# Scratch placement for the ScalarE sum-of-squares passes over PSUM banks in the post-norm junctions

A Trainium2 kernel in raw Bass, reviewed for correctness before it was run.

## The reference

~~~python
import jax, jax.numpy as jnp
from jax import lax
import numpy as np
D_MODEL = 1024
BATCH = 1
SEQ = 256
DEPTH = 2
CHUNK = 64
Q_BLOCK = 128
EPS = 1e-6
N_HEADS = 6
NOPE_DIM = 128
ROPE_DIM = 64
V_DIM = 128
Q_LORA = 384
KV_LORA = 256
ROPE_THETA = 10000.0
ATTN_WIDTH = N_HEADS * V_DIM
POOL_WINDOWS = (2, 4, 8, 16)
N_POOL_GROUPS = len(POOL_WINDOWS)
POOL_GROUP_DIM = 64
POOL_WIDTH = N_POOL_GROUPS * POOL_GROUP_DIM
MIX_WIDTH = ATTN_WIDTH + POOL_WIDTH
IN_COLS = Q_LORA + KV_LORA + ROPE_DIM + POOL_WIDTH
D_FF = 2816
N_EXPERTS = 8
TOP_K = 2
D_FF_EXPERT = 3584
N_DENSE = (DEPTH + 1) // 2
N_MOE = DEPTH // 2
kernel_name = "hybrid_mla_pool_moe_sandwich"
def rms_norm(x, g):
    xf = x.astype(jnp.float32)
    y = xf * lax.rsqrt(jnp.mean(xf * xf, axis=-1, keepdims=True) + EPS)
    return (y * g.astype(jnp.float32)).astype(x.dtype)
def rope_tables(seq):
    inv = 1.0 / (ROPE_THETA ** (jnp.arange(0, ROPE_DIM, 2, dtype=jnp.float32) / ROPE_DIM))
    ang = jnp.arange(seq, dtype=jnp.float32)[:, None] * inv[None, :]
    return jnp.cos(ang), jnp.sin(ang)
def apply_rope(x, cos, sin):
    x1, x2 = jnp.split(x.astype(jnp.float32), 2, axis=-1)
    return jnp.concatenate([x1 * cos - x2 * sin, x2 * cos + x1 * sin], axis=-1).astype(x.dtype)
def chunk_causal_mla(q_nope, q_rope, k_nope, k_rope, v):
    seq = q_nope.shape[1]
    scale = (NOPE_DIM + ROPE_DIM) ** -0.5
    outs = []
    for blk in range(seq // Q_BLOCK):
        q0, q1 = blk * Q_BLOCK, (blk + 1) * Q_BLOCK
        s = (jnp.einsum('bqhd,bkhd->bhqk', q_nope[:, q0:q1], k_nope[:, :q1])
             + jnp.einsum('bqhr,bkr->bhqk', q_rope[:, q0:q1], k_rope[:, :q1])).astype(jnp.float32) * scale
        q_chunk = jnp.arange(q0, q1) // CHUNK
        k_chunk = jnp.arange(q1) // CHUNK
        mask = k_chunk[None, :] <= q_chunk[:, None]
        s = jnp.where(mask[None, None], s, -jnp.inf)
        p = jax.nn.softmax(s, axis=-1).astype(v.dtype)
        outs.append(jnp.einsum('bhqk,bkhd->bqhd', p, v[:, :q1]))
    return jnp.concatenate(outs, axis=1)
def multiscale_pool(u, w, scale):
    b, seq, _ = u.shape
    ug = u.reshape(b, seq, N_POOL_GROUPS, POOL_GROUP_DIM)
    cs = jnp.cumsum(ug.astype(jnp.float32), axis=1)
    cs = jnp.pad(cs, ((0, 0), (1, 0), (0, 0), (0, 0)))
    t = jnp.arange(seq)
    pooled = []
    for g, win in enumerate(POOL_WINDOWS):
        start = jnp.maximum(t + 1 - win, 0)
        sums = cs[:, 1:, g] - jnp.take(cs[:, :, g], start, axis=1)
        cnt = (t + 1 - start).astype(jnp.float32)
        pooled.append(sums / cnt[None, :, None])
    pooled = jnp.stack(pooled, axis=2).astype(u.dtype) - ug
    y = jnp.einsum('bsgc,gcd->bsgd', pooled, w)
    return y.reshape(b, seq, POOL_WIDTH) * scale
def swiglu(h, w_gate, w_up, w_down):
    return (jax.nn.silu(h @ w_gate) * (h @ w_up)) @ w_down
def moe_swiglu(h, w_router, w_gate, w_up, w_down):
    logits = jnp.einsum('bsd,de->bse', h, w_router).astype(jnp.float32)
    top_val, top_idx = lax.top_k(logits, TOP_K)
    gates = jax.nn.softmax(top_val, axis=-1)
    combine = jnp.sum(jax.nn.one_hot(top_idx, N_EXPERTS, dtype=jnp.float32) * gates[..., None],
                      axis=-2).astype(h.dtype)
    out = jnp.zeros_like(h)
    for e in range(N_EXPERTS):
        out = out + combine[..., e:e + 1] * swiglu(h, w_gate[e], w_up[e], w_down[e])
    return out
def setup_inputs(seed: int = 0) -> dict:
    key = jax.random.key(seed)
    ks = iter(jax.random.split(key, 32))
    f32 = jnp.float32
    def w(shape, fan_in):
        return jax.random.normal(next(ks), shape, f32) * (fan_in ** -0.5)
    def gain(shape):
        return 1.0 + 0.05 * jax.random.normal(next(ks), shape, f32)
    return {
        "x": jax.random.normal(next(ks), (BATCH, SEQ, D_MODEL), f32),
        "attn_pre_g": gain((DEPTH, D_MODEL)),
        "attn_post_g": gain((DEPTH, D_MODEL)),
        "ffn_pre_g": gain((DEPTH, D_MODEL)),
        "ffn_post_g": gain((DEPTH, D_MODEL)),
        "w_in": w((DEPTH, D_MODEL, IN_COLS), D_MODEL),
        "q_norm_g": gain((DEPTH, Q_LORA)),
        "kv_norm_g": gain((DEPTH, KV_LORA)),
        "w_uq": w((DEPTH, Q_LORA, N_HEADS, NOPE_DIM + ROPE_DIM), Q_LORA),
        "w_ukv": w((DEPTH, KV_LORA, N_HEADS, NOPE_DIM + V_DIM), KV_LORA),
        "pool_w": w((DEPTH, N_POOL_GROUPS, POOL_GROUP_DIM, POOL_GROUP_DIM), POOL_GROUP_DIM),
        "pool_scale": gain((DEPTH, POOL_WIDTH)),
        "w_out": w((DEPTH, MIX_WIDTH, D_MODEL), MIX_WIDTH),
        "w_gate_d": w((N_DENSE, D_MODEL, D_FF), D_MODEL),
        "w_up_d": w((N_DENSE, D_MODEL, D_FF), D_MODEL),
        "w_down_d": w((N_DENSE, D_FF, D_MODEL), D_FF),
        "w_router": w((N_MOE, D_MODEL, N_EXPERTS), D_MODEL),
        "w_gate_e": w((N_MOE, N_EXPERTS, D_MODEL, D_FF_EXPERT), D_MODEL),
        "w_up_e": w((N_MOE, N_EXPERTS, D_MODEL, D_FF_EXPERT), D_MODEL),
        "w_down_e": w((N_MOE, N_EXPERTS, D_FF_EXPERT, D_MODEL), D_FF_EXPERT),
    }
def reference(x, attn_pre_g, attn_post_g, ffn_pre_g, ffn_post_g, w_in, q_norm_g, kv_norm_g,
              w_uq, w_ukv, pool_w, pool_scale, w_out, w_gate_d, w_up_d, w_down_d,
              w_router, w_gate_e, w_up_e, w_down_e):
    b, seq, _ = x.shape
    cos, sin = rope_tables(seq)
    splits = [Q_LORA, Q_LORA + KV_LORA, Q_LORA + KV_LORA + ROPE_DIM]
    for l in range(DEPTH):
        h = rms_norm(x, attn_pre_g[l])
        z = h @ w_in[l]
        c_q, c_kv, k_rope, u_pool = jnp.split(z, splits, axis=-1)
        q = jnp.einsum('bsc,chd->bshd', rms_norm(c_q, q_norm_g[l]), w_uq[l])
        q_nope, q_rope = q[..., :NOPE_DIM], q[..., NOPE_DIM:]
        kv = jnp.einsum('bsc,chd->bshd', rms_norm(c_kv, kv_norm_g[l]), w_ukv[l])
        k_nope, v = kv[..., :NOPE_DIM], kv[..., NOPE_DIM:]
        q_rope = apply_rope(q_rope, cos[:, None, :], sin[:, None, :])
        k_rope = apply_rope(k_rope, cos, sin)
        a = chunk_causal_mla(q_nope, q_rope, k_nope, k_rope, v).reshape(b, seq, ATTN_WIDTH)
        p = multiscale_pool(u_pool, pool_w[l], pool_scale[l])
        mix = jnp.concatenate([a, p], axis=-1) @ w_out[l]
        x = x + rms_norm(mix, attn_post_g[l])
        h = rms_norm(x, ffn_pre_g[l])
        if l % 2 == 0:
            i = l // 2
            f = swiglu(h, w_gate_d[i], w_up_d[i], w_down_d[i])
        else:
            i = l // 2
            f = moe_swiglu(h, w_router[i], w_gate_e[i], w_up_e[i], w_down_e[i])
        x = x + rms_norm(f, ffn_post_g[l])
    return x
_drawn_inputs = setup_inputs
def setup_inputs(seed=0):
    import zlib
    import numpy as np
    out = dict(_drawn_inputs(seed))
    spreads = {}
    factors = {}
    for name, (base, spread) in spreads.items():
        noise = np.random.default_rng([zlib.crc32(name.encode()), seed]).standard_normal(out[name].shape)
        drawn = base * np.exp(spread * noise) if base else spread * noise
        out[name] = __import__('jax').numpy.asarray(drawn.astype(out[name].dtype))
    for name, factor in factors.items():
        out[name] = (out[name] * factor).astype(out[name].dtype)
    return out
~~~

## The kernel before

This version failed with a data race:

~~~text
RaceCondition: Single-core race (core 0)
WRITE(junk_98) without proper synchronization with prior op WRITE(junk_98) which is Activation instruction #52, but this WRITE is only synchronized with Activation instructions through #49.
Prior Instruction I-591 : ACT Activation wait:S[bank_full6]>=6 out=[dt.bfloat16@junk_98_set:[[1024, 128], [1, 512]], dt.float32@small_69_set+14:[[196, 128], [1, 1]]] in=[dt.float32@bank6_set:[[512, 128], [1, 512]], 0, 0.03125, 0] func=ActivationFunctionType.Square  update:S[squares]++1
Current Instruction I-593 : ACT Activation wait:S[bank_full7]>=6 out=[dt.bfloat16@junk_98_set:[[1024, 128], [1, 512]], dt.float32@small_69_set+32:[[196, 128], [1, 1]]] in=[dt.float32@bank7_set:[[512, 128], [1, 512]], 0, 0.03125, 0] func=ActivationFunctionType.Square  update:S[squares]++1
~~~

Parts that the change does not touch are left out, as marked.

~~~python
import concourse.bass as bass
from concourse import mybir
import numpy as np
P = 128
D = 1024
SEQ = 256
TT = SEQ // P
KD = D // P
DEPTH = 2
CHUNK = 64
EPS = 1e-6
HEADS = 6
NOPE, ROPE, VDIM = 128, 64, 128
QL, KVL = 384, 256
KQ, KKV = QL // P, KVL // P
QK = NOPE + ROPE
KV = NOPE + VDIM
GROUPS, GDIM = 4, 64
WINDOWS = (2, 4, 8, 16)
POOLW = GROUPS * GDIM
IN_COLS = QL + KVL + ROPE + POOLW
HALF_IN = IN_COLS // 2
U0 = QL + KVL + ROPE
THETA = 10000.0
D_FF, D_FFE, EXPERTS = 2816, 3584, 8
FC = 256
KF = FC // P
DCH = D_FF // FC
ECH = D_FFE // FC
SLOTS = P
PASSES = SEQ // SLOTS
HG = 3
KPOS = 3 * P
NEG = -3.0e38
SCALE = float(QK) ** -0.5
BK = 512
SLOT = 2048
RING = 6
WOUT_ORDER = (3, 0, 1, 2)
PIECES = 12
P_IN, P_UQ, P_UKV, P_OUT = 0, (4, 6), (5, 7), 8
# ... lines 42 to 73 left out
JOBS, USES_BEFORE_UNITS = bank_plan()
RAW = 0
HI = RAW + RING * SLOT
LO = HI + RING * SLOT
X = LO + RING * SLOT
H = X + TT * D
GPRE = H + TT * D
GPOST = GPRE + D
ET = GPOST + D
FACC = ET + 2 * KD * SEQ
Y = FACC + TT * D
SG = Y + D
ACTS = SG + FC
AT = ACTS + 2 * FC
PICK = AT + 4 * FC
PICKG = PICK + TT * SLOTS
PGT = PICKG + TT * SLOTS
IDENT = PGT + SEQ
IOTA = IDENT + P
SMALL = IOTA + P
SMALL_N = 196
WORDS = SMALL + SMALL_N
HT = HI
Z = HT + KD * SEQ
CN = Z + TT * IN_COLS
CT = CN + TT * (QL + KVL)
RW = CT + (KQ + KKV) * SEQ
ZR = RW + 2 * KQ * HG * 2 * ROPE
KRT = ZR + TT * 2 * ROPE
TA = KRT + SEQ
TB = TA + SEQ
QT = TB + SEQ
QRT = QT + HEADS * SEQ
KT = QRT + HEADS * SEQ
V = KT + HEADS * SEQ
PR = V + TT * HEADS * VDIM
PTT = PR + HEADS * KPOS
MIXT = PTT + HEADS * KPOS
PL = MIXT + KD * SEQ
PWBD = PL + 2 * SEQ
PSC = PWBD + 2 * P
assert PSC + 2 <= X
BANDS = FACC
CS = BANDS + GROUPS * KPOS
assert CS + SEQ <= Y
MASK = Y
GQ = MASK + KPOS
GKV = GQ + QL
assert GKV + KVL <= SG
TRI = Y
ONES = TRI + P
WR = ONES + P
ROUTED_HT = ET
# ... lines 127 to 152 left out
def encoder_kernel(nc, x_in, attn_pre_g, attn_post_g, ffn_pre_g, ffn_post_g, w_in, q_norm_g, kv_norm_g,
# ... lines 154 to 156 left out
    ALU, ACT, AX = mybir.AluOpType, mybir.ActivationFunctionType, mybir.AxisListType
    ts = bass.ds
    base = (nc.sbuf_base + 63) // 64 * 64
    nc.alloc_sbuf_tensor("arena", [P, WORDS + (base - nc.sbuf_base) // 4], f32)
# ... lines 161 to 210 left out
    hT_route = at("hT_route", ROUTED_HT, [P, KD, SEQ])
    junk = at("junk", PICK, [P, D], mybir.dt.bfloat16)
    cut = [0]
    def col(n):
# ... lines 215 to 218 left out
    NORMS = [(n, t) for n in ("x", "kv", "q", "f") for t in range(TT)]
# ... lines 220 to 234 left out
    bank = [nc.alloc_psum_tensor(f"bank{i}", [P, BK], f32) for i in range(8)]
    S = nc.alloc_semaphore
# ... lines 237 to 258 left out
    eT_part, eT_ready = S("eT_part"), S("eT_ready")
    gap_ready, e2_ready, chosen_ready = S("gap_ready"), S("e2_ready"), S("chosen_ready")
    routed = S("routed")
    gu_full, silu_done, gated = S("gu_full"), S("silu_done"), S("gated")
    tr_full, aT_part, aT_ready = S("tr_full"), S("aT_part"), S("aT_ready")
    pick_ready, pick_gated_ready = S("pick_ready"), S("pick_gated_ready")
    gathered, pgT_full, pgT_ready = S("gathered"), S("pgT_full"), S("pgT_ready")
    y_ready = S("y_ready")
    spread, added = S("spread"), S("added")
    f_ready = S("f_ready")
    def jb(layer, name):
        return bank[JOBS[layer, name][0]]
    def wait_free(layer, name):
        b, _, n = JOBS[layer, name]
        if n:
            nc.tensor.wait_ge(bank_free[b], n)
    def fill(ins, layer, name):
        ins.then_inc(bank_full[JOBS[layer, name][0]], 1)
    def wait_full(eng, layer, name):
        b, n, _ = JOBS[layer, name]
        eng.wait_ge(bank_full[b], n + 1)
    def wait_drained(eng, layer, *names):
        for name in names:
            b, _, n = JOBS[layer, name]
            eng.wait_ge(bank_free[b], n + 1)
    def z_drained(eng, layer, t):
        wait_drained(eng, layer, f"z{t}0", f"z{t}1")
    root_no, square_no = {}, {}
    def drain(ins, layer, name):
        ins.then_inc(bank_free[JOBS[layer, name][0]], 1)
    def bank_k(layer, name, k=4):
        return jb(layer, name)[:, 0:k * P].rearrange("p (k n) -> p k n", k=k)
    def raw_gu(s):
        return raw[:, 2 * s * SLOT:2 * (s + 1) * SLOT].rearrange("p (k w n) -> p k w n", k=KD, w=2)
    def raw_d(s):
        return raw[:, (4 + s) * SLOT:(5 + s) * SLOT]
    def part_gu(t, s, k):
        a = 2 * s * SLOT + k * 2 * FC
        return t[:, a:a + 2 * FC]
    def half_gu(t, s, i):
        a = 2 * s * SLOT + i * SLOT
        return t[:, a:a + SLOT]
    def part_d(t, s, k, n):
        a = (4 + s) * SLOT + k * D + n * BK
        return t[:, a:a + BK]
    def slot(i):
        return raw[:, i * SLOT:(i + 1) * SLOT]
    def f32v(ap):
        return ap.bitcast(f32)
    DU = DCH * TT
    block = nc.Block()
    with block:
        @block.sync
        def _(sp):
            def attention_loads(layer):
                def piece(i, src, shape):
                    s = i % RING
                    dst = slot(s)[:, 0:shape[0] * shape[1]].rearrange("p (k n) -> p k n", k=shape[0])
                    if i >= RING:
                        sp.wait_ge(piece_used, (PIECES - 1) * layer + i - RING + 1)
                    sp.dma_start(dst, src).then_inc(piece_loaded[s], 16)
                for j in range(4):
                    piece(P_IN + j, w_in[layer, 2 * j * P:2 * (j + 1) * P, :].rearrange("(k p) n -> p k n", p=P),
                          (2, IN_COLS))
                for g in range(2):
                    piece(P_UQ[g], w_uq[layer, :, HG * g:HG * (g + 1), :].rearrange("(k p) h n -> p k (h n)", p=P),
                          (KQ, HG * QK))
                    piece(P_UKV[g], w_ukv[layer, :, HG * g:HG * (g + 1), :].rearrange("(k p) h n -> p k (h n)", p=P),
                          (KKV, HG * KV))
                for i, j in enumerate(WOUT_ORDER):
                    piece(P_OUT + i, w_out[layer, 2 * j * P:2 * (j + 1) * P, :].rearrange("(k p) n -> p k n", p=P),
                          (2, D))
            def load_gu(s, gate_w, up_w):
                sp.dma_start(raw_gu(s)[:, :, 0, :], gate_w).then_inc(raw_gu_loaded[s], 16)
                sp.dma_start(raw_gu(s)[:, :, 1, :], up_w).then_inc(raw_gu_loaded[s], 16)
            def load_d(s, down_w):
                sp.dma_start(raw_d(s).rearrange("p (k n) -> p k n", k=KF), down_w).then_inc(raw_d_loaded[s], 16)
            for t in range(TT):
                sp.dma_start(x[:, t, :], x_in[0, t * P:(t + 1) * P, :]).then_inc(x_loaded[t], 16)
            sp.dma_start(ident[:, :], c_ident).then_inc(ident_loaded, 16)
            attention_loads(0)
            def dense_gu(c, s):
                load_gu(s, w_gate_d[0, :, ts(c * FC, FC)].rearrange("(k p) n -> p k n", p=P),
                        w_up_d[0, :, ts(c * FC, FC)].rearrange("(k p) n -> p k n", p=P))
            def dense_d(c, s):
                load_d(s, w_down_d[0, ts(c * FC, FC), :].rearrange("(k p) n -> p k n", p=P))
            for c in range(2):
                sp.wait_ge(piece_used, PIECES - RING + 2 * (c + 1))
                dense_gu(c, c)
            sp.wait_ge(piece_used, PIECES - 1)
            dense_d(0, 0)
            wait_full(sp, 0, "o11")
            dense_d(1, 1)
            def dense_chunk(c, s):
                sp.wait_ge(gu_split, (c - 1) * 2)
                dense_gu(c, s)
                sp.wait_ge(d_split, c - 1)
                dense_d(c, s)
            with sp.Fori(1, DCH // 2) as j:
                for s in range(2):
                    dense_chunk(j * 2 + s, s)
            dense_chunk(DCH - 1, 0)
            sp.wait_ge(gu_split, 2 * DCH)
            sp.wait_ge(d_split, DCH)
            attention_loads(1)
            def expert_gu(e, c, s):
                load_gu(s, w_gate_e[0, ts(e, 1), :, ts(c * FC, FC)].rearrange("a (k p) n -> p (a k) n", p=P),
                        w_up_e[0, ts(e, 1), :, ts(c * FC, FC)].rearrange("a (k p) n -> p (a k) n", p=P))
            def expert_d(e, c, s):
                load_d(s, w_down_e[0, ts(e, 1), ts(c * FC, FC), :].rearrange("a (k p) n -> p (a k) n", p=P))
            def expert_chunk(n, e, c, s):
                sp.wait_ge(gu_split, (n + (DCH - 1)) * 2)
                expert_gu(e, c, s)
                sp.wait_ge(d_split, n + (DCH - 1))
                expert_d(e, c, s)
            for c in range(2):
                sp.wait_ge(piece_used, PIECES - 1 + PIECES - RING + 2 * (c + 1))
                expert_gu(0, c, c)
            sp.wait_ge(piece_used, 2 * (PIECES - 1))
            expert_d(0, 0, 0)
            wait_full(sp, 1, "o11")
            expert_d(0, 1, 1)
            with sp.Fori(1, ECH // 2) as j:
                for s in range(2):
                    expert_chunk(j * 2 + s, 0, j * 2 + s, s)
            with sp.Fori(1, EXPERTS) as e:
                with sp.Fori(0, ECH // 2) as j:
                    for s in range(2):
                        expert_chunk(e * ECH + j * 2 + s, e, j * 2 + s, s)
            sp.wait_ge(routed, 1)
            over = sp.value_load(most_int[0:1, 0:1], min_val=0, max_val=SEQ)
            with sp.If(over > SLOTS):
                with sp.Fori(EXPERTS, 2 * EXPERTS) as e:
                    with sp.Fori(0, ECH // 2) as j:
                        for s in range(2):
                            expert_chunk(e * ECH + j * 2 + s, e - EXPERTS, j * 2 + s, s)
            with sp.Else():
                sp.nop()
            for t in range(TT):
                sp.wait_ge(x_updated, 3 * TT + t + 1)
                sp.dma_start(out[0, t * P:(t + 1) * P, :], x[:, t, :]).then_inc(out_stored, 16)
            sp.wait_ge(out_stored, 16 * TT)
        @block.gpsimd
        def _(pool):
            def gains(dst, src, sem):
                pool.dma_start(dst, src.partition_broadcast(P)).then_inc(sem, 16)
            def swapped(dst, src, last):
                half = ROPE // 2
                nc.gpsimd.tensor_copy(dst[..., 0:ROPE], src)
                nc.gpsimd.tensor_copy(dst[..., ROPE:ROPE + half], src[..., half:ROPE])
                nc.gpsimd.tensor_copy(dst[..., ROPE + half:2 * ROPE], src[..., 0:half]).then_inc(last, 1)
            nc.gpsimd.memset(eps[:, :], EPS).then_inc(pad_ready, 1)
            gains(gpre[:, :], attn_pre_g[0, :], gpre_loaded)
            gains(gq[:, :], q_norm_g[0, :], glow_loaded)
            gains(gkv[:, :], kv_norm_g[0, :], glow_loaded)
            pool.dma_start(bands[:, :, :].rearrange("p g n -> p (g n)"), c_bands[:, 0:GROUPS * KPOS]).then_inc(tables_loaded, 16)
            pool.dma_start(cs[:, :], c_bands[:, GROUPS * KPOS:]).then_inc(tables_loaded, 16)
            pool.dma_start(mask[:, :], c_mask).then_inc(tables_loaded, 16)
            pool.dma_start(iota[:, :], c_iota[:, 0:P]).then_inc(tables_loaded, 16)
            pool.dma_start(rev, c_iota[:, P:]).then_inc(tables_loaded, 16)
            gains(gpost[:, :], attn_post_g[0, :], gpost_loaded)
            for layer in range(DEPTH):
                if layer:
                    pool.wait_ge(d_used, DU)
                    gains(gq[:, :], q_norm_g[1, :], glow_loaded)
                    gains(gkv[:, :], kv_norm_g[1, :], glow_loaded)
                nc.gpsimd.memset(pwbd[:, :, :], 0.0).then_inc(pad_ready, 1)
                pool.wait_ge(pad_ready, layer + 2)
                for g in range(GROUPS):
                    a = (g % 2) * GDIM
                    pool.dma_start(pwbd[a:a + GDIM, g // 2, a:a + GDIM], pool_w[layer, g, :, :]).then_inc(pool_w_loaded, 16)
                pool.dma_start(psc[:, :], pool_scale[layer, :].rearrange("(a p) -> p a", p=P),
                               allow_slow_non_contiguous=True).then_inc(pool_w_loaded, 16)
                if layer == 0:
                    pool.wait_ge(h_ready, TT)
                gains_after = ffn_pre_g[layer, :]
                if layer:
                    pool.wait_ge(h_ready, (2 * layer + 1) * TT)
                gains(gpre[:, :], gains_after, gpre_loaded)
                for t in range(TT):
                    z_drained(pool, layer, t)
                    swapped(zr[:, t, :], z[:, t, QL + KVL:U0], zr_ready)
                    i = P_UQ[t]
                    pool.wait_ge(piece_loaded[i % RING], 16 * (2 * layer + i // RING + 1))
                    w = slot(i % RING)[:, 0:KQ * HG * QK].rearrange("p (kh n) -> p kh n", n=QK)
                    swapped(rw[:, t, :, :, :].rearrange("p k h n -> p (k h) n"), w[:, :, NOPE:QK], rope_w_ready)
                pool.wait_ge(x_updated, (2 * layer + 1) * TT)
                gains(gpost[:, :], ffn_post_g[layer, :], gpost_loaded)
                if layer == 0:
                    pool.wait_ge(h_ready, 2 * TT)
                    gains(gpre[:, :], attn_pre_g[1, :], gpre_loaded)
                    pool.wait_ge(x_updated, 2 * TT)
                    gains(gpost[:, :], attn_post_g[1, :], gpost_loaded)
                else:
                    pool.dma_start(tri[:, :], c_rank[:, 0:P]).then_inc(rank_tables_loaded, 16)
                    pool.dma_start(ones[:, :], c_rank[:, P:]).then_inc(rank_tables_loaded, 16)
                    pool.dma_start(wr[:, :, :], w_router[0, :, :].rearrange("(k p) e -> p k e", p=P)).then_inc(rank_tables_loaded, 16)
        @block.scalar
        def _(act):
            copy, activation = nc.scalar.copy, nc.scalar.activation
            def square(src, width, dst, name):
                square_no[name] = len(square_no) + 1
                activation(junk[:, 0:src.free_size()], src, ACT.Square, scale=float(width) ** -0.5,
                           accum_out=dst).then_inc(squares, 1)
            def root_of(layer, n, t):
                root_no[layer, n, t] = len(root_no) + 1
                activation(root[n, t], sq[n, t], ACT.Sqrt, bias=eps[:, :]).then_inc(roots, 1)
            def norm(layer, n, t, src, width):
                square(src, width, sq[n, t], (layer, n, t))
                act.wait_ge(squares, square_no[layer, n, t])
                root_of(layer, n, t)
            def norm_of_banks(layer, name, t, folded):
                for n, dst in enumerate((sq["f", t], sq_half[t])):
                    if name == "o":
                        wait_full(act, layer, f"o{t}{n}")
                    square(jb(layer, f"{name}{t}{n}")[:, :], D, dst, (layer, name, t, n))
                act.wait_ge(mean_ready, folded)
                root_no[layer, name, t] = len(root_no) + 1
                activation(root["f", t], sq["f", t], ACT.Sqrt, bias=eps[:, :]).then_inc(roots, 1)
            def attention(layer, loaded):
                for t in range(TT):
                    if layer == 0:
                        act.wait_ge(x_loaded[t], 16)
                        norm(layer, "x", t, x[:, t, :], D)
                    wait_full(act, layer, f"hT{t}0")
                    drain(copy(hT[:, 0:4, t * P:(t + 1) * P], bank_k(layer, f"hT{t}0")), layer, f"hT{t}0")
                for t in range(TT):
                    wait_full(act, layer, f"z{t}0")
                    act.wait_ge(rs_ready, 2 * layer + t + 1)
                    drain(activation(z[:, t, 0:HALF_IN], jb(layer, f"z{t}0")[:, 0:HALF_IN], ACT.Copy, scale=rs["x", t]),
                          layer, f"z{t}0")
                    z_drained(act, layer, t)
                    norm(layer, "kv", t, z[:, t, QL:QL + KVL], KVL)
                    norm(layer, "q", t, z[:, t, 0:QL], QL)
                for t in range(TT):
                    wait_full(act, layer, f"cA{t}")
                    drain(copy(cT[:, 0:KQ, t * P:(t + 1) * P], bank_k(layer, f"cA{t}", KQ)), layer, f"cA{t}")
                wait_full(act, layer, "pooled")
                drain(copy(pl[:, :, :].rearrange("p a n -> p (a n)"), jb(layer, "pooled")[:, :]), layer, "pooled")
                def projections(g):
                    a = HG * g
                    wait_full(act, layer, f"q01_{g}")
                    drain(copy(qT[:, a:a + 2, :].rearrange("p k n -> p (k n)"), jb(layer, f"q01_{g}")[:, :]),
                          layer, f"q01_{g}")
                    wait_full(act, layer, f"k01_{g}")
                    drain(copy(kT[:, a:a + 2, :].rearrange("p k n -> p (k n)"), jb(layer, f"k01_{g}")[:, :]),
                          layer, f"k01_{g}")
                    wait_full(act, layer, f"k2_{g}")
                    drain(copy(kT[:, a + 2, :], jb(layer, f"k2_{g}")[:, 0:SEQ]), layer, f"k2_{g}")
                def exps(g):
                    for i in range(HG * g, HG * (g + 1)):
                        act.wait_ge(max_ready, HEADS * layer + i + 1)
                        for b, (a, w) in enumerate(((0, P), (P, SEQ))):
                            last = activation(pr[:, i, a:a + w], pr[:, i, a:a + w], ACT.Exp,
                                              bias=neg_max[:, 2 * i + b:2 * i + b + 1],
                                              accum_out=p_sum[:, 2 * i + b:2 * i + b + 1])
                        last.then_inc(exp_ready, 1)
                def transposed(g):
                    for i in range(HG * g, HG * (g + 1)):
                        wait_full(act, layer, f"pT{i}")
                        drain(copy(prT[:, i, :], jb(layer, f"pT{i}")[:, 0:KPOS]), layer, f"pT{i}")
                def attended(g):
                    for i in range(HG * g, HG * (g + 1)):
                        wait_full(act, layer, f"a{i}")
                        drain(copy(mixT[:, i, :], jb(layer, f"a{i}")[:, 0:SEQ]), layer, f"a{i}")
                projections(0)
                exps(0)
                projections(1)
                transposed(0)
                exps(1)
                attended(0)
                transposed(1)
                attended(1)
                round_gu(0, 0, loaded)
                round_gu(0, 1)
            def junction(layer, name, t):
                number = 2 * layer + (name == "f")
                norm_of_banks(layer, name, t, number * TT + t + 1)
                act.wait_ge(x_updated, number * TT + t + 1)
                norm((layer, name), "x", t, x[:, t, :], D)
            def round_gu(s, i, loaded=None, used=None):
                if loaded is not None:
                    act.wait_ge(raw_gu_loaded[s], loaded)
                if used is not None:
                    act.wait_ge(gu_full, used)
                copy(half_gu(hi, s, i), half_gu(raw, s, i)).then_inc(gu_hi, 1)
            def round_d(s, loaded, used=None):
                act.wait_ge(raw_d_loaded[s], loaded)
                if used is not None:
                    act.wait_ge(d_used, used)
                copy(hi[:, (4 + s) * SLOT:(5 + s) * SLOT], raw_d(s)).then_inc(d_hi, 1)
            def round_aT(u, s):
                act.wait_ge(tr_full, u + 1)
                act.wait_ge(d_used, u - 1)
                copy(aT_hi[:, s, :, :].rearrange("p k n -> p (k n)"), bank[2 + s][:, 0:FC]).then_inc(aT_part, 1)
            def silu(u, s, scale=1.0):
                act.wait_ge(gu_full, u + 1)
                if not (isinstance(u, int) and u == 0):
                    act.wait_ge(gated, u)
                activation(sg[:, :], bank[s][:, 0:FC], ACT.Silu, scale=scale).then_inc(silu_done, 1)
            def dense():
                for t in range(TT):
                    junction(0, "o", t)
                    if t:
                        silu(0, 0, rs["x", 0])
                    for i in range(2):
                        wait_full(act, 0, f"fT{t}{i}")
                        copy(eT_hi[:, 4 * i:4 * i + 4, t * P:(t + 1) * P], bank_k(0, f"fT{t}{i}")).then_inc(eT_part, 1)
                def unit(c, t, s, first=False, more=True):
                    u = c * 2 + t
                    if t == 0:
                        round_d(s, loaded_d(c, s), None if isinstance(c, int) and c < 2 else (c - 1) * 2)
                    if not (first and t == 0):
                        if first:
                            act.wait_ge(tr_full, 1)
                            copy(aT_hi[:, 0, :, :].rearrange("p k n -> p (k n)"), bank[2][:, 0:FC]).then_inc(aT_part, 1)
                        else:
                            round_aT(u - 1, 1 - t)
                    if more:
                        if t == 0:
                            round_gu(1 - s, 0, loaded_gu(c + 1, 1 - s), None if first else c * 2)
                        else:
                            round_gu(1 - s, 1)
                    if not (first and t == 0):
                        silu(u, t, rs["x", t])
                def loaded_gu(c, s):
                    return ((c - s) // 2 + 1) * 32 if isinstance(c, int) else (c - s) * 16 + 32
                def loaded_d(c, s):
                    return ((c - s) // 2 + 1) * 16 if isinstance(c, int) else (c - s) * 8 + 16
                for t in range(TT):
                    unit(0, t, 0, first=True)
                for t in range(TT):
                    unit(1, t, 1)
                with act.Fori(1, DCH // 2) as j:
                    for s in range(2):
                        for t in range(TT):
                            unit(j * 2 + s, t, s)
                for t in range(TT):
                    unit(DCH - 1, t, 0, more=False)
                round_aT(DU - 1, 1)
                for t in range(TT):
                    act.wait_ge(d_used, DU - 1 + t)
                    junction(0, "f", t)
            def route():
                for t in range(TT):
                    junction(1, "o", t)
                    wait_full(act, 1, f"fT{t}0")
                    drain(copy(hT_route[:, 0:4, t * P:(t + 1) * P], bank_k(1, f"fT{t}0")), 1, f"fT{t}0")
                act.wait_ge(gap_ready, 1)
                activation(e2, gap, ACT.Exp).then_inc(e2_ready, 1)
            PRE = ((DCH + 1) // 2, DCH // 2)
            def gathered_rounded(e):
                for i in range(2):
                    act.wait_ge(gathered, e * 2 + i + 1)
                    copy(eT_hi[:, 4 * i:4 * i + 4, 0:SLOTS], bank[6 + i][:, :].rearrange("p (k n) -> p k n", k=4))\
                        .then_inc(eT_part, 1)
            def sums_out(e):
                act.wait_ge(d_used, e * ECH + (ECH + DU))
                copy(y[:, 0:BK], bank[4][:, :]).then_inc(y_ready, 1)
            def expert(e, first_one, last_one):
                def one(c_pair, s, more=True):
                    start = isinstance(c_pair, int) and c_pair == 0 and s == 0
                    tail = isinstance(c_pair, int) and c_pair == ECH // 2 - 1 and s == 1
                    n = e * ECH + c_pair * 2 + s
                    k = e * (ECH // 2) + c_pair
                    u = n + DU
                    round_d(s, (k + 1 + PRE[s]) * 16, n + (DU - 1))
                    if not start:
                        round_aT(u - 1, 1 - s)
                    if more:
                        round_gu(1 - s, 0, (k + s + 1 + PRE[1 - s]) * 32, u)
                    if start and not first_one:
                        sums_out(e - 1)
                    silu(u, s)
                    if tail:
                        if not last_one:
                            act.wait_ge(gu_full, u + 1)
                            gathered_rounded(e + 1)
                        round_aT(u, s)
                        act.wait_ge(pgT_full, e + 1)
                        copy(pgT[:, :], bank[0][:, 0:SEQ]).then_inc(pgT_ready, 1)
                    if more:
                        round_gu(1 - s, 1)
                for s in range(2):
                    one(0, s)
                with act.Fori(1, ECH // 2 - 1) as j:
                    for s in range(2):
                        one(j, s)
                one(ECH // 2 - 1, 0)
                one(ECH // 2 - 1, 1, more=not last_one)
            def experts(first):
                k = first * (ECH // 2)
                if first:
                    for i in range(2):
                        round_gu(0, i, (k + 1 + PRE[0]) * 32 if i == 0 else None, first * ECH + DU - 1 if i == 0 else None)
                gathered_rounded(first)
                expert(first, True, False)
                with act.Fori(first + 1, first + EXPERTS - 1) as e:
                    expert(e, False, False)
                expert(first + EXPERTS - 1, False, True)
                sums_out(first + EXPERTS - 1)
            act.wait_ge(pad_ready, 1)
            attention(0, 32)
            dense()
            attention(1, (PRE[0] + 1) * 32)
            route()
            experts(0)
            act.wait_ge(routed, 1)
            over = act.value_load(most_int[0:1, 0:1], min_val=0, max_val=SEQ)
            with act.If(over > SLOTS):
                experts(EXPERTS)
            with act.Else():
                act.nop()
            act.wait_ge(f_ready, 1)
            for t in range(TT):
                norm(DEPTH, "f", t, facc[:, t, :], D)
        @block.vector
        def _(dve):
            V_ = nc.vector
# ... lines 678 to 688 left out
            def junction(layer, name, t):
                number = 2 * layer + (name == "f")
                dve.wait_ge(gpost_loaded, 16 * (number + 1))
                for n in range(2):
                    a = n * BK
                    dve.wait_ge(squares, square_no[layer, name, t, n])
                    drain(V_.tensor_tensor(h[:, t, a:a + BK], jb(layer, f"{name}{t}{n}")[:, :], gpost[:, a:a + BK],
                                           ALU.mult), layer, f"{name}{t}{n}")
                V_.tensor_tensor(sq["f", t], sq["f", t], sq_half[t], ALU.add).then_inc(mean_ready, 1)
# ... lines 698 to 796 left out
            def low_aT(u, s):
                dve.wait_ge(aT_part, u + 1)
                V_.tensor_tensor(aT_lo[:, s, :, :].rearrange("p k n -> p (k n)"), bank[2 + s][:, 0:FC],
                                 f32v(aT_hi[:, s, :, :]).rearrange("p k n -> p (k n)"), ALU.subtract)\
                    .then_inc(aT_ready, 1)
            def gate_up(u, s, scale=None):
                dve.wait_ge(silu_done, u + 1)
                if scale is None:
                    V_.tensor_tensor(acts[:, s, :], sg[:, :], bank[s][:, FC:2 * FC], ALU.mult).then_inc(gated, 1)
                else:
                    V_.scalar_tensor_tensor(acts[:, s, :], bank[s][:, FC:2 * FC], scale, sg[:, :], ALU.mult, ALU.mult)\
                        .then_inc(gated, 1)
            def dense():
# ... lines 810 to 845 left out
            def route():
# ... lines 847 to 858 left out
                wait_drained(dve, 1, "logits")
                def top(src, m, oh):
                    link(V_.tensor_reduce(m, src, AX.X, ALU.max))
                    link(V_.tensor_tensor(eq, src, over_e(m), ALU.is_equal))
                    link(V_.tensor_tensor(key, eq, revb, ALU.mult))
                    link(V_.tensor_reduce(kk, key, AX.X, ALU.max))
# ... lines 865 to 900 left out
            def sums_out(e):
                dve.wait_ge(d_used, e * ECH + (ECH + DU))
                V_.tensor_copy(y[:, BK:2 * BK], bank[5][:, :]).then_inc(y_ready, 1)
            def add(e, t):
                for n in range(2):
                    dve.wait_ge(spread, e * 4 + (2 * t + n + 1))
                    V_.tensor_tensor(facc[:, t, n * BK:(n + 1) * BK], facc[:, t, n * BK:(n + 1) * BK],
                                     bank[6 + n][:, :], ALU.add).then_inc(added, 1)
            def expert(e, first, first_one, last_one):
# ... lines 910 to 971 left out
            with dve.If(over > SLOTS):
                V_.tensor_scalar(rank, rank, -float(SLOTS), None, ALU.add).then_inc(routed, 1)
                dve.wait_ge(routed, 2)
                experts(EXPERTS)
# ... lines 976 to 986 left out
        def _(pe):
# ... lines 988 to 997 left out
            def attention(layer):
# ... lines 999 to 1051 left out
                fill(last, layer, "pooled")
                def over_k(dst, ks, lhs, rhs, name=None, piece_before=False):
                    for k in range(ks):
                        last = mm(dst, lhs(k), rhs(k), start=(k == 0), stop=(k == ks - 1))
                        if piece_before and k == 0:
                            last.then_inc(piece_used, 1)
                    if name:
                        fill(last, layer, name)
                def projections(g):
# ... lines 1061 to 1063 left out
                    if g == 0:
                        drained("cA0", "cA1")
                    def q(dst, i, name=None):
                        over_k(dst, KQ, lambda k: wq[:, k, i, 0:NOPE], lambda k: cT[:, k, :], name)
                    def key(dst, i, name=None, piece_before=False):
                        over_k(dst, KKV, lambda k: wkv[:, k, i, 0:NOPE], lambda k: cT[:, KQ + k, :], name, piece_before)
                    def rope(dst, i, name=None):
                        over_k(dst, KQ, lambda k: rw[:, g, k, i, :], lambda k: cT[:, k, :], name)
                    wait_free(layer, f"q01_{g}")
                    q(jb(layer, f"q01_{g}")[:, 0:SEQ], 0)
# ... lines 1074 to 1142 left out
                for t in range(TT):
                    for n in range(2):
                        wait_free(layer, f"o{t}{n}")
                    for i, j in enumerate(WOUT_ORDER):
# ... lines 1147 to 1155 left out
                        for k in range(2):
                            for n in range(2):
                                last = mm(jb(layer, f"o{t}{n}")[:, :], mixT[:, 2 * j + k, t * P:(t + 1) * P],
                                          w[:, k, n * BK:(n + 1) * BK], start=(i == 0 and k == 0), stop=(i == 3 and k == 1))
                                if i == 3 and k == 1:
                                    fill(last, layer, f"o{t}{n}")
                        if t == 1 and i < 3:
                            last.then_inc(piece_used, 1)
            def split_mm(dst, a_hi, a_lo, b_hi, b_lo, start, stop):
                mm(dst, a_hi, b_hi, start=start, stop=False)
                mm(dst, a_hi, b_lo, start=False, stop=False)
                return mm(dst, a_lo, b_hi, start=False, stop=stop)
            def gate_up(s, b, tok, ks):
                for k in ks:
# ... lines 1170 to 1183 left out
            FIRST_K, SECOND_K = range(0, KD // 2), range(KD // 2, KD)
# ... lines 1185 to 1258 left out
            def scatter(e, t):
# ... lines 1260 to 1263 left out
                for n in range(2):
                    mm(bank[6 + n][:, :], pgT[:, t * P:(t + 1) * P], y[:, n * BK:(n + 1) * BK],
                       start=True, stop=True).then_inc(spread, 1)
            def expert(e, first_one, last_one):
# ... lines 1268 to 1333 left out
_INS = ["x", "attn_pre_g", "attn_post_g", "ffn_pre_g", "ffn_post_g", "w_in", "q_norm_g", "kv_norm_g", "w_uq", "w_ukv",
        "pool_w", "pool_scale", "w_out", "w_gate_d", "w_up_d", "w_down_d", "w_router", "w_gate_e", "w_up_e", "w_down_e"]
def kernel(**inputs):
# ... lines 1337 to 1341 left out
    for name, a in given.items():
        arrays[f"in_{name}"] = a
        args.append(nc.dram_tensor(f"in_{name}", a.shape, mybir.dt.from_np(a.dtype), kind="ExternalInput").ap())
    out = nc.dram_tensor("out_0", (1, SEQ, D), mybir.dt.float32, kind="ExternalOutput").ap()
# ... lines 1346 to 1349 left out
~~~

## The change

The post-norm takes its mean square straight from the two PSUM banks that hold a token tile's 1024 columns, one ScalarE Square pass per bank with an accumulator output. The elementwise result of each pass is discarded into the bf16 scratch `junk`. The change gives `square` an offset and sends the second bank's discarded output to the second 512 columns, so the two passes can run back to back without a `squares` wait between them.

~~~diff
--- before.py
+++ after.py
@@ -455,11 +455,11 @@
                     pool.dma_start(wr[:, :, :], w_router[0, :, :].rearrange("(k p) e -> p k e", p=P)).then_inc(rank_tables_loaded, 16)
         @block.scalar
         def _(act):
             copy, activation = nc.scalar.copy, nc.scalar.activation
-            def square(src, width, dst, name):
+            def square(src, width, dst, name, at=0):
                 square_no[name] = len(square_no) + 1
-                activation(junk[:, 0:src.free_size()], src, ACT.Square, scale=float(width) ** -0.5,
+                activation(junk[:, at:at + src.free_size()], src, ACT.Square, scale=float(width) ** -0.5,
                            accum_out=dst).then_inc(squares, 1)
             def root_of(layer, n, t):
                 root_no[layer, n, t] = len(root_no) + 1
                 activation(root[n, t], sq[n, t], ACT.Sqrt, bias=eps[:, :]).then_inc(roots, 1)
@@ -470,9 +470,9 @@
             def norm_of_banks(layer, name, t, folded):
                 for n, dst in enumerate((sq["f", t], sq_half[t])):
                     if name == "o":
                         wait_full(act, layer, f"o{t}{n}")
-                    square(jb(layer, f"{name}{t}{n}")[:, :], D, dst, (layer, name, t, n))
+                    square(jb(layer, f"{name}{t}{n}")[:, :], D, dst, (layer, name, t, n), n * BK)
                 act.wait_ge(mean_ready, folded)
                 root_no[layer, name, t] = len(root_no) + 1
                 activation(root["f", t], sq["f", t], ACT.Sqrt, bias=eps[:, :]).then_inc(roots, 1)
             def attention(layer, loaded):
~~~

## The check

The check is the build for the chip, then a run in the instruction-level simulator with its race detector on. The run must end, and the outputs must be finite and agree with the reference within bounds. The ways it can end:

A. it passes
B. a data race: two accesses to the same memory (SBUF, PSUM or DRAM) that nothing orders, a PSUM bank conflict among them
C. a semaphore race: a wait that different increments can meet, or an increment or clear that is not ordered with a wait and can change what the wait sees
D. deadlock or hang: instructions wait on each other for ever, whether the build finds the cycle, the simulator stops, or the run times out
E. NaN or inf turns up in an output or on the way
F. wrong values: finite, but they differ from the reference by more than the check allows
G. a read of memory that was never written or still holds another tile's data, or an access out of bounds
H. the build refuses the kernel: no space, an operand or instruction that the hardware rules do not allow, or a check of the builder such as low-precision accumulation
I. the chip stops the program with an error

## The review, before the run

**Scratch `junk`.** Only ScalarE's `square` writes it, and nobody reads its contents. The reported pair was Activation #52 and the next one, both on `junk[:, 0:512]`. No wait on ScalarE's own progress lay between them. With `n * BK` the pair covers columns 0:512 and 512:1024, which are disjoint bytes in every partition. The tile is `[P, D]` bf16, so 512 + 512 = 1024 ends exactly at its edge. In words it is 512, the size of PICK plus PICKG (256 + 256).

**Other writers of the upper half.** Before the first junction, the last writer of 512:1024 is `norm(0, "x", 1)`. It is followed by `act.wait_ge(squares, square_no[layer, n, t])`. The kv and q norms touch only 0:256 and 0:384, and each is waited on as well.

Inside a junction, the full-width x norm follows the two half passes. ScalarE first waits on `mean_ready`. VectorE increments that only after waiting on `squares` for both halves, so both writes are ordered. The detector follows such chains: "through #49" is the last `attended(1)` copy, known to ScalarE only through PE's `bank_full`.

The next tile's half passes follow the x norm's own `squares` wait. The same holds for `junction(0, "f", t)`, `junction(1, "o", t)` and the two final norms over `facc`.

**Alias with the expert pick tiles.** The x norm already wrote all 1024 columns in every junction, after the half passes. The new upper-half write therefore adds no reach in time or space. Before the final norms, `act.wait_ge(f_ready, 1)` is unchanged.

**Accumulator outputs.** The destinations `sq["f", t]` and `sq_half[t]` are different columns (+14 and +32 in the report). VectorE adds them in place after both `squares` waits, and ScalarE takes the root after `mean_ready`. The next junction rewrites them only after a `x_updated` wait, which lies behind the earlier root.

**PSUM banks.** VectorE reads `o{t}{n}` only after the square of that same bank, through `dve.wait_ge(squares, square_no[layer, name, t, n])`. ScalarE may then be on the other bank. PE refills only after VectorE's `drain`, which is behind the square. For "f", ScalarE waits `d_used >= DU - 1 + t`, which is 21 and then 22. These match the last units of tile 0 and tile 1 with DU = 22.

**Counts.** The number of `square` calls is unchanged. Keys `(layer, name, t, n)`, `((layer, name), "x", t)` and `(DEPTH, "f", t)` do not collide, so `len(square_no) + 1` stays in step. No square sits in a hardware loop. `folded` runs 1 to 6 over three junctions, and VectorE adds one to `mean_ready` per tile. `gpost_loaded` needs 16, 32 and 48 in the visible junctions, which the pool queue supplies.

**Deadlock.** No wait is added or removed. The ScalarE to VectorE to ScalarE chain (squares, mean_ready, roots, x_updated) has no visible cycle.

**Python and numerics.** The parameter `at` shadows the tile helper only inside `square`, which does not call it. The default 0 keeps every other caller unchanged. Each half is scaled by D^-0.5, so the two sums add to the mean. The discarded output's position does not affect the accumulator.

**Least trust.** The earlier run stopped at the first junction, so everything after it is unproven by that run. That covers the rest of VectorE's junction (partly left out), the "f" junction out of the accumulation banks, layer 1, and the expert loops. Same-engine ordering there, such as the reciprocal feeding the x update, and the bank counts from `bank_plan` cannot be read from the visible code. If something fails, another unordered pair in that stretch is the likeliest. The visible links all close.

Chances: A 0.68, B 0.15, C 0.03, D 0.04, E 0.02, F 0.05, G 0.01, H 0.01, I 0.01.

Forecast: A

## The result

The version passed the check.

## Why

The earlier run names the fault exactly. I-591 and I-593 are two ScalarE Square passes. The first reads bank6 and the second reads bank7, and both write `junk_98_set:[[1024, 128], [1, 512]]`, the same 512 columns. The second is "only synchronized with Activation instructions through #49", while the first is #52. Being on one engine did not count as an order for the detector.

Counting back in code order from the first junction's first Square gives two `round_gu` copies and then the last copy of `attended(1)`. If waits take no number, that copy is #49. This fits the second Square learning of ScalarE's past only through PE's `bank_full`.

**The pair itself.** The passes now write `junk[:, at:at + src.free_size()]` with `at` equal to `n * BK`. That is columns 0:512 and 512:1024 of a `[P, D]` tile. The sets are disjoint and the second ends at the edge, so this pair needs no order. A step smaller than 512 would have left an overlap and the same kind of report. A larger step would have run past the tile.

**The next full-width write.** In the same junction, `norm((layer, name), "x", t, x[:, t, :], D)` writes all 1024 columns, over both halves. Two waits order it.
- VectorE runs `dve.wait_ge(squares, square_no[layer, name, t, n])` for both halves before it increments `mean_ready`.
- ScalarE runs `act.wait_ge(mean_ready, folded)` before the root, and so before that norm.

The norm also stands behind `act.wait_ge(x_updated, number * TT + t + 1)`; the VectorE lines that raise `x_updated` are left out.

**The write before the pair.** The upper half is now also written at the start of each junction. Its previous writer is a full-width norm, and that norm ends with `act.wait_ge(squares, square_no[layer, n, t])` ahead of its root. The narrow kv and q norms have the same wait. Without it, the order between the norm and the next half passes would have to come from some other chain.

**The memory under `junk`.** The tile starts at `PICK` and takes 1024 bf16 columns, which is 512 words. `PICK` and `PICKG` take 2 · 128 words each, so it fits over them exactly. An fp32 scratch of the same shape would have reached across `PGT`, `IDENT` and `IOTA`. The final norms come after `act.wait_ge(f_ready, 1)`, a line the change leaves alone.

**Sums and counters.** The two sums go to `sq["f", t]` and `sq_half[t]`, seen in the report at offsets +14 and +32. The scratch position does not enter them. The number of `square` calls and increments is the same as before, so every value in `square_no` still matches its wait.

The pass shows that no other unordered pair was found in what the check executed, and that the values agree within the bounds. It does not show whether the branch for `over > SLOTS` was taken. Much of the VectorE and PE code is left out, so the orders there are known from the result and not from reading. The other repair, a `squares` wait between the two passes with one shared scratch, was not run.

## On a chip

The Trainium skill's ScalarE page gives sqrt a loose error budget, though it measured at most 58 ULP over [1,2), so the accuracy of the Sqrt roots still needs measuring on a chip. The Vector page reports a ScalarE accumulator output read stale as the next operation's `scale` operand when no semaphore stood between; here the code puts the `squares` or `mean_ready` wait between each visible Square and its root. No chip run is shown.

## The review in hindsight

The forecast was right. The deciding step was to check more than the reported pair: it followed the full-width x norm over both halves through `squares` on VectorE and `mean_ready` back to ScalarE, and it found the `squares` wait that closes each earlier norm.

One sentence is too strong: "The new upper-half write therefore adds no reach in time or space." The upper half, which lies over `PICKG`, is now written earlier in each junction than before, ahead of the x norm. What closes this for `junk` is the wait after the previous full-width norm, which the review does cite elsewhere. For the pick tiles, the lines that would show it are left out.

The review also names #49 as the last `attended(1)` copy without counting. The count does agree with that, if waits take no number.

The remaining chance of a second race was placed on the stretch after the reported pair, part of it left out, which was a fair reading of a run that had stopped early.

## What to carry to other kernels

A discarded output is still a write: two ScalarE instructions that drop results into the same scratch need either an order or separate bytes, as the first run's report shows. When scratch is split to do without a wait, check that the pieces are disjoint and end inside the tile. Then check that the next write covering all pieces is ordered after each of them, and that each piece's new first write is ordered after whatever used those bytes before.
